# Transformer layer: gated convolution and latent attention mixers, convolutional FFN, embedding gate

A Trainium2 kernel in Tile, and a series of changes to it. Each change is traced through the code, then its result is given.

The kernel runs one layer over 1024 positions, with features on the partitions and positions on the free axis. Most matmul operands are split into F32R high and low parts, and, outside the attention-weighted sum, three of the four part products are summed in PSUM; the wide projections use seven half-size block products per pair of weight tiles (`first_row` and `pair`). Most of SBUF is divided into 51 numbered slots, many handed out by `Ring` objects, and asking for a slot with another dtype opens a new tile under the same tag. Weights arrive by DMA in `raws` slots, are split on the Scalar engine with Vector or GpSimd into `wblk` or named slots, and feed TensorE, while longer-lived results are spilled to DRAM tiles. The order across engines and DMAs comes from semaphores generated out of the recorded reads and writes of each tile.

## The inputs

The reference program's inputs, by name, type and shape:

~~~text
x: float32 [1, 1024, 1024]
p: float32 [1, 1, 1024, 256]
positions: int32 [1, 1024]
g_mix_pre: float32 [1, 1024]
w_in: float32 [1, 1024, 4256]
conv_a_w: float32 [1, 3, 512]
w_a_out: float32 [1, 512, 1024]
g_q_lat: float32 [1, 384]
w_q_up: float32 [1, 384, 768]
g_kv_lat: float32 [1, 256]
w_kv_up: float32 [1, 256, 1024]
w_b_out: float32 [1, 512, 1024]
w_o: float32 [1, 1024, 1024]
g_mix_post: float32 [1, 1024]
g_ffn_pre: float32 [1, 1024]
w_ffn_up: float32 [1, 1024, 5632]
conv_ffn_w: float32 [1, 3, 5632]
b_ffn_conv: float32 [1, 5632]
w_ffn_down: float32 [1, 2816, 1024]
g_ffn_post: float32 [1, 1024]
w_ple_proj: float32 [1, 256, 1024]
w_ple_gate: float32 [1, 1024, 1024]
g_ple_post: float32 [1, 1024]
~~~

## The kernel

This version passes the check below.

~~~python
import math
from contextlib import ExitStack
import concourse.bass as bass
import concourse.tile as tile
from concourse import bass_utils, mybir
from concourse._compat import with_exitstack
from concourse.masks import make_identity
F32 = mybir.dt.float32
F32R = mybir.dt.float32r
I32 = mybir.dt.int32
AF = mybir.ActivationFunctionType
ALU = mybir.AluOpType
AX = mybir.AxisListType
P = 128
S = 1024
HALF = 512
D = 1024
NH = 8
EPS = 1e-6
SCALE = 96 ** -0.5
NEG = -3.0e38
MAGIC = 12582912.0
NFF = 22
NSLOT = 51
QUADS = (9, 13, 17, 21, 25, 29, 34, 38)
NBLK = 7
INV_2PI_BITS = 0x28BE60DB9391054A
def _turn_parts(n):
    parts = []
    v = INV_2PI_BITS
    top = 62
    for i in range(n):
        lo = top - 12 * (i + 1)
        parts.append(float((v >> lo) & 0xFFF) * 2.0 ** (lo - 64))
    return parts
COL = {}
_n = 0
for _name, _cnt in (
    ("g_mix_pre", 8), ("g_q_lat", 3), ("g_kv_lat", 2), ("g_mix_post", 8), ("g_ffn_pre", 8),
    ("g_ffn_post", 8), ("g_ple_post", 8), ("conv_a", 12), ("conv_f", 132), ("b_f", 44),
    ("inv", 1), ("sign", 1),
):
    COL[_name] = _n
    _n += _cnt
NVEC = _n
class Ring:
    def __init__(self, items):
        self.items = list(items)
        self.n = 0
    def __call__(self):
        self.n += 1
        return self.items[(self.n - 1) % len(self.items)]
    def become(self, items):
        k = self.n % len(self.items)
        old = self.items[k:] + self.items[:k]
        self.items = [i for i in items if i not in old] + [i for i in old if i in items]
        self.n = 0
@with_exitstack
def kernel_body(
    ctx: ExitStack,
    tc: tile.TileContext,
    x: bass.AP,
    p: bass.AP,
    pos: bass.AP,
    vec: bass.AP,
    w_ple: bass.AP,
    w_in: bass.AP,
    w_aout: bass.AP,
    w_q: bass.AP,
    w_k: bass.AP,
    w_v: bass.AP,
    w_bout: bass.AP,
    w_o: bass.AP,
    w_up: bass.AP,
    w_down: bass.AP,
    w_gate: bass.AP,
    out: bass.AP,
):
    nc = tc.nc
    V, G, A = nc.vector, nc.gpsimd, nc.scalar
    cpool = ctx.enter_context(tc.tile_pool(name="const", bufs=1))
    apool = ctx.enter_context(tc.tile_pool(name="slots", bufs=1, reuse_waits="tile"))
    tiny = ctx.enter_context(tc.tile_pool(name="tiny", bufs=4))
    pspool = ctx.enter_context(tc.tile_pool(name="ps", bufs=1, space=bass.MemoryType.PSUM))
    dram = ctx.enter_context(tc.tile_pool(name="dram", bufs=1, space=bass.MemoryType.DRAM))
    psum = pspool.tile([P, 8 * HALF], F32, name="psum")
    held = [(None, None)] * NSLOT
    quad_of = {b + j: (b, j) for b in QUADS for j in range(4)}
    def slot(i, dt):
        b, j = quad_of.get(i, (i, None))
        if held[b][0] != dt:
            n = S if j is None else 4 * S
            held[b] = (dt, apool.tile([P, n], dt, tag=f"s{b}", name=f"s{b}"))
        t = held[b][1]
        return t if j is None else t[:, j * S : (j + 1) * S]
    def several(slots, dt, h):
        b, j = quad_of[slots[0]]
        slot(slots[0], dt)
        v = held[b][1].rearrange("p (k h n) -> p k h n", k=4, h=2)
        return v[:, j : j + len(slots), h, :]
    def f32(i):
        return slot(i, F32)
    def f32r(i):
        return slot(i, F32R)
    def hs(h):
        return slice(h * HALF, (h + 1) * HALF)
    def single(i, h):
        return f32(i)[:, hs(h)]
    def singles(*slots):
        return [(i, h) for i in slots for h in range(2)]
    def parts(i):
        return f32r(i)[:, hs(0)], f32r(i)[:, hs(1)]
    def f(ap):
        return ap.bitcast(F32)
    def bank(i, n=1):
        return psum[:, i * HALF : (i + n) * HALF]
    vecs = cpool.tile([P, NVEC], F32, name="vecs")
    ones = cpool.tile([P, P], F32, name="ones")
    ident = cpool.tile([P, P], F32, name="ident")
    V.memset(ones, 1.0)
    make_identity(nc, ident)
    def col(name, i=0):
        c = COL[name] + i
        return vecs[:, c : c + 1]
    d_e = dram.tile([8, P, S], F32, name="d_e")
    d_l = dram.tile([6, P, S], F32, name="d_l")
    d_yp = dram.tile([4, P, S], F32, name="d_yp")
    d_ya = dram.tile([8, P, S], F32, name="d_ya")
    d_sg = dram.tile([16, P, S], F32, name="d_sg")
    d_h1 = dram.tile([8, P, S], F32, name="d_h1")
    d_z = dram.tile([NFF, P, S], F32, name="d_z")
    d_f = dram.tile([NFF, P, S], F32, name="d_f")
    d_v = dram.tile([NH, P, 8, P], F32, name="d_v")
    d_trig = dram.tile([2, P, P], F32, name="d_trig")
    wblk = Ring(range(NBLK))
    def split(src, hi, lo, eng=None):
        A.copy(hi, src)
        (eng or V).tensor_sub(lo, src, f(hi))
    def block(src, eng=None, dst=None):
        n = src.shape[1]
        hi, lo = parts(wblk() if dst is None else dst)
        split(src, hi[:, :n], lo[:, :n], eng or G)
        return hi, lo
    def wide(src, eng):
        hi, lo = f32r(wblk()), f32r(wblk())
        split(src, hi, lo, eng)
        return [(hi[:, hs(i)], lo[:, hs(i)]) for i in range(2)]
    def load_w(src, raws, cols=1024, dst=(None, None), eng=None):
        raw = f32(raws())
        nc.sync.dma_start(raw[:, :cols], src)
        return [block(raw[:, c : min(c + HALF, cols)], eng, d) for c, d in zip(range(0, cols, HALF), dst)]
    def load_all(w, raws, others):
        where = [None] * NBLK + list(others)
        return [load_w(w[c], raws, dst=where[2 * c : 2 * c + 2]) for c in range(8)]
    def linear(out_ps, w, wc, X, half, cs=None, start=True, stop=True):
        n = len(X)
        cs = cs or slice(0, HALF)
        for a, (pw, px) in enumerate(((0, 0), (1, 0), (0, 1))):
            for k in range(n):
                c = wc + k * P
                nc.tensor.matmul(
                    out_ps,
                    w[c // HALF][pw][:, c % HALF : c % HALF + P],
                    X[k][half][px][:, cs],
                    start=start and a == 0 and k == 0,
                    stop=stop and a == 2 and k == n - 1,
                )
    def rstd(acc, dim, sb, rb, n=HALF):
        nb = n // P
        sums, R = bank(sb)[:, :nb], bank(rb)[:, :n]
        for j in range(nb):
            nc.tensor.matmul(
                sums[:, j : j + 1], acc[:, j * P : (j + 1) * P], ones[:, 0:1], start=True, stop=True
            )
        v, t, r = (tiny.tile([P, 4], F32, tag=f"rs_{x}", name=f"rs_{x}")[:, :nb] for x in "vtr")
        V.tensor_scalar(v, sums, 1.0 / dim, EPS, op0=ALU.mult, op1=ALU.add)
        A.activation(t, v, AF.Sqrt)
        V.reciprocal(r, t)
        V.tensor_mul(t, r, r)
        V.tensor_mul(t, t, v)
        V.tensor_scalar(t, t, -0.5, 1.5, op0=ALU.mult, op1=ALU.add)
        V.tensor_mul(r, r, t)
        for j in range(nb):
            nc.tensor.transpose(R[:, j * P : (j + 1) * P], r[:, j : j + 1].to_broadcast([P, P]), ident)
        return R
    def square_sum(acc, src, accs, sqs):
        n = src.shape[1]
        sq = single(*(accs if acc is None else sqs)())[:, :n]
        A.activation(sq, src, AF.Square)
        if acc is None:
            return sq
        V.tensor_add(acc, acc, sq)
        return acc
    def x_blocks(u, slots):
        names = ("B11", "B21", "B22", "T2", "T3", "T1", "T4")
        where = {n: slots[4 * i : 4 * i + 4] for i, n in enumerate(names)}
        B = {}
        def operand(name, k0, h, n=2):
            B[name] = [parts(i) for i in where[name]]
            if where[name][0] not in quad_of:
                n = 1
            for i in range(0, 4, n):
                if n == 1:
                    split(single(u[k0 + i], h), *B[name][i], V)
                else:
                    to, of = where[name][i : i + n], u[k0 + i : k0 + i + n]
                    split(several(of, F32, h), several(to, F32R, 0), several(to, F32R, 1), V)
        def first():
            operand("B11", 0, 0)
            operand("B21", 4, 0)
        def sub(dst, a, b):
            d, a_, b_ = (several(u[k : k + 4], F32, h) for k, h in (dst, a, b))
            V.tensor_sub(d, a_, b_)
        def second():
            b11, b12, b21, b22 = (0, 0), (0, 1), (4, 0), (4, 1)
            operand("B22", 4, 1)
            sub(b11, b12, b11)
            sub(b12, b22, b12)
            sub(b22, b22, b11)
            operand("T2", 4, 1)
            sub(b21, b21, b22)
        def third():
            operand("T3", 0, 1)
            operand("T1", 0, 0)
            operand("T4", 4, 0)
        return B, first, second, third
    def prod(pt, w, blk):
        for a, (pw, px) in enumerate(((0, 0), (1, 0), (0, 1))):
            for k in range(4):
                nc.tensor.matmul(
                    pt, w[pw][:, k * P : (k + 1) * P], blk[k][px],
                    start=a == 0 and k == 0, stop=a == 2 and k == 3,
                )
    def first_row(src, B, raws, banks, d11, m1, add=False):
        raw = f32(raws())
        nc.sync.dma_start(raw, src)
        w = wide(raw, V)
        b1, b2 = bank(banks()), bank(banks())
        prod(b1, w[0], B["B11"])
        A.copy(m1, b1)
        prod(b2, w[1], B["B21"])
        if add:
            G.tensor_add(d11, d11, m1)
            V.tensor_add(d11, d11, b2)
        else:
            V.tensor_add(d11, b2, m1)
    def pair(src0, src1, B, raws, banks, out0, out1, early=False, hooks=(), add=None):
        r0, r1 = f32(raws()), f32(raws())
        nc.sync.dma_start(r1, src1)
        nc.sync.dma_start(r0, src0)
        d11, d12, d21, d22 = out0[:, hs(0)], out0[:, hs(1)], out1[:, hs(0)], out1[:, hs(1)]
        a11, a12, a21, a22 = r0[:, hs(0)], r0[:, hs(1)], r1[:, hs(0)], r1[:, hs(1)]
        def times(w, name):
            pt = bank(banks())
            prod(pt, w, B[name])
            return pt
        if not early:
            A11, A12 = wide(r0, V)
        A22 = block(a22, G)
        G.tensor_add(a22, a21, a22)
        G.tensor_sub(a21, a11, a21)
        V.tensor_sub(a11, a22, a11)
        V.tensor_sub(a12, a12, a11)
        S2, S4 = wide(r0, V)
        S3, S1 = wide(r1, V)
        m1, u3 = (d12, d21) if add is None else add
        u2 = m1
        if not early:
            A.copy(m1, times(A11, "B11"))
            V.tensor_add(d11, times(A12, "B21"), m1)
        V.tensor_add(u2, times(S2, "T2"), m1)
        V.tensor_add(u3, times(S3, "T3"), u2)
        if add is not None:
            for d, u_ in ((d22, u3), (d21, u3), (d12, u2)):
                G.tensor_add(d, d, u_)
        pt = times(S1, "T1")
        for hook in hooks[:1]:
            hook()
        V.tensor_add(d22, u3 if add is None else d22, pt)
        V.tensor_add(d12, d12, pt)
        V.tensor_add(d21, d21, times(A22, "T4"))
        pt = times(S4, "B22")
        for hook in hooks[1:]:
            hook()
        V.tensor_add(d12, d12, pt)
    raws = Ring([7, 8, 42, 43])
    mm = Ring(range(6))
    SS, RB = 6, 7
    u = [*range(38, 42), *range(34, 38)]
    ps, rw = [f32(raws()) for _ in range(2)], [f32(raws()) for _ in range(2)]
    pX = [[None, None] for _ in range(2)]
    wple = [[None, None] for _ in range(2)]
    def load_p(h):
        for k in range(2):
            nc.sync.dma_start(ps[k][:, hs(h)], p[k * P : (k + 1) * P, hs(h)])
    def load_wple(c, i):
        nc.sync.dma_start(rw[c][:, hs(i)], w_ple[c][:, hs(i)])
    def load_x(h, ks):
        for k in ks:
            nc.sync.dma_start(single(u[k], h), x[k * P : (k + 1) * P, hs(h)])
    def split_p(h):
        for k in range(2):
            pX[k][h] = parts(21 + 2 * h + k)
            split(ps[k][:, hs(h)], *pX[k][h], V)
    load_p(0)
    load_wple(0, 0)
    A.dma_start(vecs, vec)
    load_x(0, range(4))
    load_wple(0, 1)
    load_x(0, range(4, 8))
    load_p(1)
    for i in range(2):
        load_wple(1, i)
    load_x(1, range(8))
    split_p(0)
    for i in range(2):
        wple[0][i] = block(rw[0][:, hs(i)], V if i == 0 else G)
    split_p(1)
    for i in range(2):
        wple[1][i] = block(rw[1][:, hs(i)], G)
    sqs, accs = Ring(singles(44)), Ring(singles(45))
    es = Ring(range(29, 33))
    B, first, second, third = x_blocks(u, [*range(9, 33), *range(38, 42)])
    for h in range(2):
        acc = None
        for k in range(8):
            acc = square_sum(acc, single(u[k], h), accs, sqs)
        R = rstd(acc, D, SS, RB)
        for k in range(8):
            t = single(u[k], h)
            V.scalar_tensor_tensor(t, t, col("g_mix_pre", k), R, op0=ALU.mult, op1=ALU.mult)
        if h == 0:
            first()
        e_ = [f32(es()) for _ in range(4)]
        for hh in range(2):
            for i in range(4):
                pt = bank(mm())
                linear(pt, wple[h], i * 2 * P, pX, hh)
                A.copy(e_[i][:, hs(hh)], pt)
        for i in range(4):
            A.dma_start(d_e[4 * h + i], e_[i])
    wblk.become([*range(NBLK), 33, 50])
    def gate_pair(i, o, o2, early=False, hooks=()):
        pair(w_in[17 + 2 * i], w_in[18 + 2 * i], B, raws, mm, f32(o), f32(o2), early, hooks)
        for j, o_ in enumerate((o, o2)):
            for h in range(2):
                A.activation(single(o_, h), single(o_, h), AF.Sigmoid)
            A.dma_start(d_sg[2 * i + j], f32(o_))
    early, spilled = [47, 48, 45, 49], 2
    NE = len(early) + spilled
    for i in range(NE):
        o = f32(early[(i - NE) % len(early)])
        first_row(w_in[17 + 2 * i], B, raws, mm, o[:, hs(0)], o[:, hs(1)])
        if i < spilled:
            nc.sync.dma_start(d_z[i], o)
    second()
    third()
    others = Ring([44, 46])
    for n, i in enumerate([*range(spilled, NE), *range(spilled)]):
        o = early[n % len(early)]
        if n >= len(early):
            nc.sync.dma_start(f32(o), d_z[i])
        gate_pair(i, o, others(), True)
    def rotary_tables():
        tb = iter(range(11))
        def tt():
            i = next(tb)
            return f32(36 + i // 8)[:, (i % 8) * P : (i % 8 + 1) * P]
        posi = tt().bitcast(I32)
        A.dma_start(posi, pos)
        ang, ahr, al, r1, big, small, y, sn, cs = (tt() for _ in range(9))
        V.tensor_copy(ang, posi)
        V.tensor_scalar_mul(ang, ang, col("inv"))
        ah = tiny.tile([P, P], F32R, name="ah", bufs=1)
        V.tensor_copy(ah, ang)
        V.tensor_copy(ahr, f(ah))
        V.tensor_sub(al, ang, ahr)
        c = _turn_parts(5)
        def frac_of(dst, a, part):
            V.tensor_scalar(r1, a, part, MAGIC, op0=ALU.mult, op1=ALU.add)
            V.tensor_scalar(r1, r1, MAGIC, None, op0=ALU.subtract)
            V.scalar_tensor_tensor(dst, a, part, r1, op0=ALU.mult, op1=ALU.subtract)
        def frac(t_):
            V.tensor_scalar(r1, t_, MAGIC, MAGIC, op0=ALU.add, op1=ALU.subtract)
            V.tensor_sub(t_, t_, r1)
        frac_of(big, ahr, c[0])
        frac(big)
        for a, part in ((ahr, c[1]), (al, c[0])):
            frac_of(y, a, part)
            V.tensor_add(big, big, y)
        frac(big)
        frac_of(small, ahr, c[2])
        frac_of(y, al, c[1])
        V.tensor_add(small, small, y)
        for a, part in ((al, c[2]), (ahr, c[3]), (al, c[3]), (ahr, c[4])):
            V.scalar_tensor_tensor(small, a, part, small, op0=ALU.mult, op1=ALU.add)
        V.tensor_add(big, big, small)
        frac(big)
        V.tensor_scalar(y, big, -1.0, None, op0=ALU.mult)
        V.tensor_max(y, y, big)
        V.tensor_scalar(y, y, -1.0, 0.25, op0=ALU.mult, op1=ALU.add)
        V.tensor_scalar(big, big, 0.49999997, -0.49999997, op0=ALU.min, op1=ALU.max)
        A.activation(sn, big, AF.Sin, scale=2.0 * math.pi)
        A.activation(cs, y, AF.Sin, scale=2.0 * math.pi)
        A.dma_start(d_trig[0], cs)
        A.dma_start(d_trig[1], sn)
    def conv3(dst, src, ws, bias=None):
        w0, w1, w2 = ws
        if bias is None:
            A.activation(dst, src, AF.Copy, scale=w2)
        else:
            A.activation(dst, src, AF.Identity, bias=bias, scale=w2)
        for i, w in ((1, w1), (2, w0)):
            V.scalar_tensor_tensor(dst[:, i:], src[:, : S - i], w, dst[:, i:], op0=ALU.mult, op1=ALU.add)
    for g in range(2):
        ys = [34, 35]
        v, e = f32(47), f32(48)
        for j in range(2):
            ct = 2 * g + j
            pair(w_in[4 + ct], w_in[8 + ct], B, raws, mm, v, e)
            V.tensor_mul(v, v, e)
            conv3(f32(ys[j]), v, [col("conv_a", ct * 3 + i) for i in range(3)])
        if g == 0:
            rotary_tables()
        pair(w_in[2 * g], w_in[2 * g + 1], B, raws, mm, v, e)
        for j, z in ((1, e), (0, v)):
            V.tensor_mul(f32(ys[j]), f32(ys[j]), z)
            A.dma_start(d_yp[2 * g + j], f32(ys[j]))
    outs = Ring([47, 48, 34])
    Rs = {}
    for grp, dim, pairs in (("kv", 256, ((3, 4),)), ("q", 384, ((0, 1), (2, 5)))):
        acc = [None, None]
        for k0, k1 in pairs:
            o = outs(), outs()
            w1 = w_in[12 + k1] if k1 < 5 else w_in[33]
            pair(w_in[12 + k0], w1, B, raws, mm, f32(o[0]), f32(o[1]))
            for k, o_ in zip((k0, k1), o):
                A.dma_start(d_l[k], f32(o_))
                if k < 5:
                    for h in range(2):
                        acc[h] = square_sum(acc[h], single(o_, h), accs, sqs)
        for h in range(2):
            R = rstd(acc[h], dim, SS, RB)
            Rs[grp, h] = single(35 if grp == "kv" else 36, h)
            A.copy(Rs[grp, h], R)
    outs = Ring([47, 48, 34, 44])
    yX = [[None, None] for _ in range(4)]
    w_ao = []
    def mixer_in():
        for k, i in enumerate(range(9, 13)):
            nc.sync.dma_start(f32(i), d_yp[k])
        for k, i in enumerate(range(9, 13)):
            for h in range(2):
                yX[k][h] = parts((25 if h == 0 else 29) + k)
                split(single(i, h), *yX[k][h], V if h else G)
    def mixer_load():
        w_ao.append(load_w(w_aout[len(w_ao)], raws))
    for i in range(NE, 8):
        gate_pair(i, outs(), outs(), hooks=(mixer_in, mixer_load) if i == 7 else ())
    raws = Ring([7, 8])
    wblk.become(range(NBLK))
    lraw = Ring([46, 45, 47])
    lops = Ring([*range(9, 17), 48, 49])
    sas = Ring([40, 41])
    vss = Ring([17, 18])
    lX = [[None, None] for _ in range(5)]
    T = [f32(34), f32(37)]
    qfs, wqs = Ring(singles(45)), Ring([47, 44])
    Qs = Ring([19, 20, 17, 18])
    KE = [[21], [22]]
    KO = [[23, 46], [24]]
    def mixer_out(ft, h):
        pt = bank(mm())
        linear(pt, w_ao[ft // 2], (ft % 2) * 4 * P, yX, h)
        V.tensor_mul(sa[-1][:, hs(h)], sa[-1][:, hs(h)], pt)
        if h:
            A.dma_start(d_ya[ft], sa[-1])
    def latent(k, grp, g, i):
        l = f32(lraw())
        nc.sync.dma_start(l, d_l[k])
        for h in range(2):
            t = l[:, hs(h)]
            V.scalar_tensor_tensor(t, t, col(g, i), Rs[grp, h], op0=ALU.mult, op1=ALU.mult)
            lX[k][h] = parts(lops())
            split(t, *lX[k][h], G)
    def rotary_key():
        trig, kr = f32(38), f32(39)
        for g in range(8):
            src = d_trig[g // 2 % 2].rearrange("(b f) c -> f b c", f=16)
            nc.sync.dma_start(trig[g * 16 : (g + 1) * 16, :].rearrange("f (b c) -> f b c", b=8), src)
        nc.sync.dma_start(kr, d_l[5])
        V.tensor_scalar_mul(trig, trig, col("sign"))
        V.tensor_mul(kr, kr, trig)
        for odd, t in enumerate(T):
            a, z = (0, 64) if odd else (64, 0)
            V.tensor_scalar_mul(t[a : a + 64], trig[a : a + 64], SCALE)
            G.memset(t[z : z + 64], SCALE)
        for a in range(0, P, 64):
            A.copy(trig[a : a + 32], kr[a + 32 : a + 64])
            A.copy(trig[a + 32 : a + 64], kr[a : a + 32])
        G.tensor_add(kr, kr, trig)
        for slots, a in ((KE, 64), (KO, 0)):
            for h in range(2):
                for i in slots[h]:
                    hi, lo = parts(i)
                    split(kr[a : a + 64, hs(h)], hi[a : a + 64], lo[a : a + 64])
    def value(tt_):
        pt = bank(mm())
        h, o = tt_ // 4, (tt_ % 4) * P
        n = 0
        for part, pw in ((0, 0), (0, 1), (1, 0)):
            for k in range(2):
                nc.tensor.matmul(
                    pt, lX[3 + k][h][part][:, o : o + P], wv[k][pw], start=n == 0, stop=n == 5,
                )
                n += 1
        vs = f32r(vss()).rearrange("p (a b d) -> p a b d", b=2, d=P)
        src = pt.rearrange("p (a b d) -> p a b d", b=2, d=64)
        for i, (hi_, lo_) in enumerate(((0, 64), (64, 0))):
            split(src[:, :, i, :], vs[:, :, i, hi_ : hi_ + 64], vs[:, :, i, lo_ : lo_ + 64])
        nc.sync.dma_start(
            d_v[:, :, tt_, :].rearrange("h p d -> p h d"), f(vs.rearrange("p a b d -> p (a b) d"))
        )
    wq = {}
    def query_load(hd):
        if hd < NH:
            raw = single(7, hd % 2)[:, :384]
            nc.sync.dma_start(raw, w_q[hd])
            wq[hd] = [block(raw, None, wqs())]
    def query(hd, h, banks):
        if hd == NH:
            return
        pt = bank(banks())
        linear(pt, wq[hd], 0, lX[0:3], h)
        t = single(*qfs())
        V.tensor_mul(t, pt, T[hd % 2][:, hs(h)])
        q = Qs()
        split(t, *parts(q), G)
        Q[hd, h] = q
    def key(pr, h, banks):
        if pr == NH // 2:
            return
        pt = bank(banks())
        linear(pt, wk, pr * 2 * P, lX[3:5], h)
        for odd, slots in enumerate((KE[h], KO[h])):
            i = slots[pr % len(slots)]
            a = 64 * odd
            hi, lo = parts(i)
            split(pt[a : a + 64], hi[a : a + 64], lo[a : a + 64])
            K[2 * pr + odd, h] = i
    Q, K = {}, {}
    for k in (3, 4):
        latent(k, "kv", "g_kv_lat", k - 3)
    wv = load_w(w_v, raws, dst=(44, 45))
    sa = []
    extra = {
        2: lambda: [latent(k, "q", "g_q_lat", k) for k in range(3)],
        4: rotary_key,
        13: lambda: key(0, 0, mm),
        14: lambda: [query(0, h, mm) for h in range(2)],
    }
    extra.update({5 + t: (lambda t=t: value(t)) for t in range(8)})
    for n in range(16):
        if n % 4 == 0 and n < 12:
            mixer_load()
        if n % 2 == 0:
            sa.append(f32(sas()))
            nc.sync.dma_start(sa[-1], d_sg[n // 2])
        mixer_out(n // 2, n % 2)
        if n == 3:
            wk = load_w(w_k, raws, dst=(50, 33))
        if n == 11:
            query_load(0)
        if n in extra:
            extra[n]()
    oX = [[None, None] for _ in range(4)]
    mX = [[None, None] for _ in range(8)]
    oslots = range(25, 33)
    zt = [parts(42), parts(43)]
    vts = Ring([0, 1])
    prr = Ring([5, 8, 38, 39, 40, 41])
    tts = Ring([4, 2, 3, 6])
    ops = Ring(singles(35) + [(36, 0)])
    obs = Ring([f32(36)[:, HALF + i * 256 : HALF + (i + 1) * 256] for i in range(2)])
    sbk, tpb, pob = Ring(range(4)), Ring([4, 5, 6]), Ring([7])
    for pair_ in zt:
        for t in pair_:
            G.memset(f(t[:, 256:384]), 0.0)
    def scores(hd, b):
        prs = []
        for i in (2 * b, 2 * b + 1):
            n = P * (i + 1)
            if n > HALF and sbk.n % 2:
                sbk()
            st_ = bank(sbk(), 2 if n > HALF else 1)
            if n > HALF:
                sbk()
            h, o = i // 4, (i % 4) * P
            q = parts(Q[hd, h])
            for part_q, part_k in ((0, 0), (0, 1), (1, 0)):
                for kh in range((n + HALF - 1) // HALF):
                    lo_ = kh * HALF
                    w_ = max(min(n - lo_, HALF), 256)
                    nc.tensor.matmul(
                        st_[:, lo_ : lo_ + w_],
                        q[part_q][:, o : o + P],
                        parts(K[hd, kh])[part_k][:, 0:w_],
                        start=part_q == 0 and part_k == 0,
                        stop=part_q == 1,
                    )
            V.memset(st_[0:64, n - 64 : n], NEG)
            nm, sm, ri = (tiny.tile([P, 1], F32, tag=x_, name=x_) for x_ in ("nm", "sm", "ri"))
            V.reduce_max(nm, st_[:, 0:n], axis=AX.X, negate=True)
            pr = f32(prr())
            A.activation(pr[:, 0:n], st_[:, 0:n], AF.Exp, bias=nm, accum_out=sm)
            V.reciprocal(ri, sm)
            (V if n <= 256 else G).tensor_scalar(pr[:, 0:n], pr[:, 0:n], ri, 1.0, op0=ALU.mult, op1=ALU.mult)
            prs.append(pr)
        return prs
    def weighted(hd, b, prs, vt, o):
        po = bank(pob())
        def times_v(kp, th, tl):
            for kk in range(2):
                kt = 2 * kp + kk
                for t_, part in ((th, 0), (tl, 1)):
                    nc.tensor.matmul(
                        po[:, 0:256], vt[:, kt, :], t_[:, kk * 256 : (kk + 1) * 256],
                        start=kt == 0 and part == 0, stop=kt == 2 * b + 1 and part == 1,
                    )
        for kp in range(b + 1):
            pt = bank(tpb())
            for kk in range(2):
                kt = 2 * kp + kk
                for qi in range(2):
                    c0 = (kk * 2 + qi) * P
                    if kt <= 2 * b + qi:
                        nc.tensor.transpose(pt[:, c0 : c0 + P], prs[qi][:, kt * P : (kt + 1) * P], ident)
            if kp == b:
                th, tl = zt[b % 2]
                split(pt[:, 0:256], th[:, 0:256], tl[:, 0:256])
                split(pt[:, 384:512], th[:, 384:512], tl[:, 384:512])
            else:
                th, tl = parts(tts())
                split(pt, th, tl)
            if kp:
                times_v(kp - 1, *z)
            z = th, tl
        times_v(b, *z)
        oh = obs()
        a, z = (64, 0) if hd % 2 else (0, 64)
        A.copy(oh[a : a + 64], po[z : z + 64, 0:256])
        V.tensor_add(o[b // 2][a : a + 64, (b % 2) * 256 : (b % 2 + 1) * 256], po[a : a + 64, 0:256], oh[a : a + 64])
    steps = [(hd, b) for hd in range(NH) for b in range(4)]
    nxt = scores(0, 0)
    for n, (hd, b) in enumerate(steps):
        if b == 0:
            query_load(hd + 1)
            vt = f32r(vts()).rearrange("p (t d) -> p t d", d=P)
            nc.sync.dma_start(f(vt), d_v[hd])
            if hd % 2 == 0:
                key(hd // 2, 1, tpb)
                opair = [single(*ops()) for h in range(2)]
        prs, nxt = nxt, scores(*steps[n + 1]) if n + 1 < len(steps) else None
        if b == 1 and hd % 2:
            key((hd + 1) // 2, 0, tpb)
        if b in (1, 2):
            query(hd + 1, b - 1, tpb)
        weighted(hd, b, prs, vt, opair)
        if b == 3 and hd % 2:
            for h in range(2):
                oX[hd // 2][h] = parts(oslots[hd - 1 + h])
                split(opair[h], *oX[hd // 2][h])
    mm = Ring(range(4))
    mg = Ring(range(42, 51))
    for ft in range(8):
        if ft % 2 == 0:
            w = load_w(w_bout[ft // 2], raws)
        ya, sb = f32(mg()), f32(mg())
        nc.sync.dma_start(ya, d_ya[ft])
        nc.sync.dma_start(sb, d_sg[8 + ft])
        for h in range(2):
            ya_, sb_ = ya[:, hs(h)], sb[:, hs(h)]
            pt = bank(mm())
            linear(pt, w, (ft % 2) * 4 * P, oX, h)
            V.tensor_mul(sb_, sb_, pt)
            V.tensor_add(ya_, ya_, sb_)
            mX[ft][h] = parts(9 + 8 * h + ft)
            split(ya_, *mX[ft][h])
    u = [*range(38, 42), *range(34, 38)]
    wos = load_all(w_o, raws, range(25, 34))
    sqs, accs, sqs2, accs2 = (Ring(singles(i)) for i in (46, 47, 48, 49))
    xrs = Ring(singles(42, 43))
    sbk, rbk = Ring([4, 5, 6]), Ring([7])
    B, first, second, third = x_blocks(u, [*range(9, 33), *range(38, 42)])
    for h in range(2):
        acc = None
        for ft in range(8):
            pt = bank(mm())
            linear(pt, wos[ft], 0, mX, h)
            A.copy(single(u[ft], h), pt)
            acc = square_sum(acc, pt, accs, sqs)
        R = rstd(acc, D, sbk(), rbk())
        acc = None
        for k in range(8):
            xr = single(*xrs())
            nc.sync.dma_start(xr, x[k * P : (k + 1) * P, hs(h)])
            y = single(u[k], h)
            V.scalar_tensor_tensor(y, y, col("g_mix_post", k), R, op0=ALU.mult, op1=ALU.mult)
            (G if k % 2 else V).tensor_add(y, y, xr)
            nc.sync.dma_start(d_h1[k, :, hs(h)], y)
            acc = square_sum(acc, y, accs2, sqs2)
        R = rstd(acc, D, sbk(), rbk())
        for k in range(8):
            y = single(u[k], h)
            V.scalar_tensor_tensor(y, y, col("g_ffn_pre", k), R, op0=ALU.mult, op1=ALU.mult)
        if h == 0:
            first()
        else:
            second()
    wblk.become([*range(NBLK), 45, 50])
    zs, ts_ = [34, 35, 36, 37], Ring([48, 49])
    tps = Ring([4, 6])
    early = [44, 33, 46, 47]
    spilled = 8
    NE = len(early) + spilled
    for j in range(NE):
        z0 = f32(early[(j - NE) % len(early)])
        first_row(w_up[j], B, raws, mm, z0[:, hs(0)], z0[:, hs(1)])
        if j < spilled:
            nc.sync.dma_start(d_z[j], z0)
    third()
    raws = Ring([7, 8, 42, 43])
    mm = Ring(range(4))
    free = [*zs]
    with_, without = [*range(spilled, NE), *range(spilled)], [*range(NE, NFF)]
    order = [j for two in zip(with_, without) for j in two] + with_[len(without):]
    for j in order:
        if j in without:
            z0 = free.pop(0)
        elif j >= spilled:
            z0 = early[j - spilled]
        else:
            z0 = free.pop(0)
            nc.sync.dma_start(f32(z0), d_z[j])
        z1 = free.pop(0)
        free += [z0, z1]
        pair(w_up[j], w_up[NFF + j], B, raws, mm, f32(z0), f32(z1), j < NE)
        cv = []
        for z, ti in ((z0, j), (z1, NFF + j)):
            t = bank(tps(), 2)
            conv3(t, f32(z), [col("conv_f", ti * 3 + i) for i in range(3)], col("b_f", ti))
            cv.append(t)
        fo = f32(ts_())
        A.activation(fo, cv[0], AF.Gelu_apprx_tanh)
        V.tensor_mul(fo, fo, cv[1])
        nc.sync.dma_start(d_f[j], fo)
    mm = Ring(range(6))
    raws = Ring([7, 8])
    wblk.become(range(NBLK))
    yacc = [i for two in zip(free[:4], free[4:]) for i in two]
    extra = [42, 43, 48, 49]
    m1s = [single(*i) for i in singles(45, 50)]
    plans = (
        (range(9, 13), range(13, 17), [21, 25, 29, 38, 17, 0, 9]),
        (range(13, 17), range(21, 25), [25, 38, 17, 0, 9, 29, 13]),
    )
    u3s = singles(24)
    for g, (u0, u1, starts) in enumerate(plans):
        u = [*u0, *u1]
        for k in range(8):
            nc.sync.dma_start(f32(u[k]), d_f[8 * g + k])
        B, first, second, third = x_blocks(u, [i for a in starts for i in (range(a, a + 4) if a else extra)])
        first()
        for i in range(4):
            d11 = single(yacc[2 * i], 0)
            first_row(w_down[8 * g + 2 * i], B, raws, mm, d11, m1s[i] if g else single(yacc[2 * i], 1), bool(g))
        second()
        third()
        for i in range(4):
            w0 = 8 * g + 2 * i
            pair(
                w_down[w0], w_down[w0 + 1], B, raws, mm, f32(yacc[2 * i]), f32(yacc[2 * i + 1]), True,
                add=(m1s[i], single(*u3s[i % 2])) if g else None,
            )
    fops = [[*range(25, 29), 38, 39], [*range(29, 33), 17, 18]]
    fraw = Ring(singles(21, 22, 23))
    fX = [[None, None] for _ in range(6)]
    for h in range(2):
        for k in range(6):
            raw = single(*fraw())
            nc.sync.dma_start(raw, d_f[16 + k, :, hs(h)])
            fX[k][h] = parts(fops[h][k])
            split(raw, *fX[k][h], V if h else G)
    def down(fX, w, h, o):
        pt = bank(mm())
        n = len(fX)
        linear(pt, w, (o % (8 // n)) * n * P, fX, h)
        y = single(yacc[o], h)
        V.tensor_add(y, y, pt)
    fs = ((16, fX[:4]), (20, fX[4:]))
    hrs = Ring(singles(24, 21))
    sqs, sqs2, accs = Ring(singles(48)), Ring(singles(49)), Ring(singles(50))
    hX = [[None, None] for _ in range(8)]
    hslots = range(9, 17), [*range(17, 21), *range(38, 42)]
    SS, RB = 6, 7
    def second_residual(h):
        acc = None
        for k in range(8):
            acc = square_sum(acc, single(yacc[k], h), accs, sqs)
        R = rstd(acc, D, SS, RB)
        for k in range(8):
            hr = single(*hrs())
            nc.sync.dma_start(hr, d_h1[k, :, hs(h)])
            y = single(yacc[k], h)
            V.scalar_tensor_tensor(y, y, col("g_ffn_post", k), R, op0=ALU.mult, op1=ALU.mult)
            (G if k % 2 else V).tensor_add(hr, hr, y)
            hX[k][h] = parts(hslots[h][k])
            split(hr, *hX[k][h], V if k % 2 else G)
    for h in range(2):
        for c, fX_ in fs:
            n = 8 // len(fX_)
            for c_ in range(8 // n):
                w = load_w(w_down[c + c_], raws)
                for o in range(c_ * n, (c_ + 1) * n):
                    down(fX_, w, h, o)
        second_residual(h)
    mm = Ring(range(4))
    sbk, rbk = Ring([4, 5, 6]), Ring([7])
    ers, ors = Ring(singles(22, 23)), Ring(singles(42, 24, 21, 7, 8))
    wgs = load_all(w_gate, raws, [*range(25, 29), 43, *range(29, 33)])
    for h, o, n in ((0, 0, 512), (1, 0, 256), (1, 256, 256)):
        acc = None
        cs = slice(o, o + n)
        base = h * HALF + o
        for ft in range(8):
            er = single(*ers())[:, :n]
            nc.sync.dma_start(er, d_e[ft, :, base : base + n])
            pt = bank(mm())[:, :n]
            linear(pt, wgs[ft], 0, hX, h, cs)
            g_ = single(yacc[ft], h)[:, cs]
            A.activation(g_, pt, AF.Sigmoid)
            V.tensor_mul(g_, g_, er)
            acc = square_sum(acc, g_, accs, sqs2)
        R = rstd(acc, D, sbk(), rbk(), n)
        for k in range(8):
            o_ = single(*ors())[:, :n]
            g_ = single(yacc[k], h)[:, cs]
            hi, lo = hX[k][h]
            G.tensor_add(o_, f(hi[:, cs]), f(lo[:, cs]))
            V.scalar_tensor_tensor(g_, g_, col("g_ple_post", k), R, op0=ALU.mult, op1=ALU.mult)
            (G if k in (0, 2, 4) else V).tensor_add(o_, o_, g_)
            (nc.sync if k % 2 else A).dma_start(out[k * P : (k + 1) * P, base : base + n], o_)
_INV_FREQ_BITS = [
    0x3F800000, 0x3F0FF59A, 0x3EA1E89B, 0x3E361887, 0x3DCCCCCD, 0x3D6655C2, 0x3D0186E3, 0x3C91AD39,
    0x3C23D70A, 0x3BB8449C, 0x3B4F3E38, 0x3AE91528, 0x3A83126F, 0x3A136A16, 0x39A5CB60, 0x393A7753,
]
def _layout(inputs):
    import numpy as np
    a = {k: np.asarray(v) for k, v in inputs.items()}
    def blocks(w, per):
        K, Fo = w.shape
        t = w.reshape(K // P, P, Fo // P // per, per, P).transpose(2, 1, 3, 0, 4)
        return np.ascontiguousarray(t).reshape(Fo // P // per, P, per * K)
    def cols(v):
        return v.reshape(-1, P).T
    def cols3(w):
        return w.reshape(3, -1, P).transpose(2, 1, 0).reshape(P, -1)
    def swapped(w):
        return np.concatenate([w, w[..., 16:], w[..., :16]], axis=-1)
    w_in = a["w_in"][0]
    w_q = a["w_q_up"][0].reshape(384, 8, 96)
    nope, rot = w_q[:, :, :64], swapped(w_q[:, :, 64:])
    w_q = np.concatenate(
        [np.concatenate([(nope, rot), (rot, nope)][i % 2], axis=2)[:, i] for i in range(8)], axis=1
    )
    w_kv = a["w_kv_up"][0].reshape(256, 8, 128)
    down = a["w_ffn_down"][0]
    w_kr = np.tile(swapped(w_in[:, 2176:2208]), 2)
    inv = np.array(_INV_FREQ_BITS, np.uint32).view(np.float32)
    sign = np.array([1.0] * 32 + [-1.0] * 16 + [1.0] * 16, np.float32)
    vec = np.concatenate(
        [
            cols(a["g_mix_pre"][0]), cols(a["g_q_lat"][0]), cols(a["g_kv_lat"][0]), cols(a["g_mix_post"][0]),
            cols(a["g_ffn_pre"][0]), cols(a["g_ffn_post"][0]), cols(a["g_ple_post"][0]),
            cols3(a["conv_a_w"][0]), cols3(a["conv_ffn_w"][0]), cols(a["b_ffn_conv"][0]),
            np.tile(inv, 8)[:, None], np.tile(sign, 2)[:, None],
        ],
        axis=1,
    )
    return {
        "x": a["x"][0].T,
        "p": a["p"][0, 0].T,
        "pos": np.repeat(a["positions"].reshape(8, P), 16, axis=0),
        "vec": vec,
        "w_ple": blocks(a["w_ple_proj"][0], 4),
        "w_in": np.concatenate([blocks(w_in[:, :2176], 1), blocks(w_in[:, 2208:], 1), blocks(w_kr, 1)], axis=0),
        "w_aout": blocks(a["w_a_out"][0], 2),
        "w_q": blocks(w_q, 1),
        "w_k": blocks(w_kv[:, :, :64].reshape(256, 512), 4)[0],
        "w_v": w_kv[:, :, 64:].reshape(2, P, 512).transpose(1, 0, 2).reshape(P, 1024),
        "w_bout": blocks(a["w_b_out"][0], 2),
        "w_o": blocks(a["w_o"][0], 1),
        "w_up": blocks(a["w_ffn_up"][0], 1),
        "w_down": np.concatenate(
            [blocks(down[:1024], 1), blocks(down[1024:2048], 1), blocks(down[2048:2560], 2), blocks(down[2560:], 4)],
            axis=0,
        ),
        "w_gate": blocks(a["w_ple_gate"][0], 1),
    }
_INS = [
    "x", "p", "pos", "vec", "w_ple", "w_in", "w_aout", "w_q", "w_k", "w_v", "w_bout", "w_o",
    "w_up", "w_down", "w_gate",
]
_OUTS = [((1024, 1024), "float32")]
def kernel(**inputs):
    import numpy as _np
    import concourse.bacc as _bacc
    import concourse.tile as _tile
    from concourse import mybir as _mybir
    from concourse.bass_utils import run_bass_kernel_spmd as _run
    inputs = _layout(inputs)
    nc = _bacc.Bacc("TRN2", target_bir_lowering=False, num_devices=1)
    arrays, args = {}, []
    for name in _INS:
        a = _np.ascontiguousarray(inputs[name])
        arrays[f"in_{name}_dram"] = a
        args.append(nc.dram_tensor(f"in_{name}_dram", a.shape, _mybir.dt.from_np(a.dtype), kind="ExternalInput").ap())
    for i, (shape, dtype) in enumerate(_OUTS):
        dt = _mybir.dt.from_np(_np.dtype(dtype))
        args.append(nc.dram_tensor(f"out_{i}_dram", shape, dt, kind="ExternalOutput").ap())
    with _tile.TileContext(nc, schedule_with_timeline_sim=True) as tc:
        kernel_body(tc, *args)
    r = _run(nc, [arrays], core_ids=[0])
    got = r.results[0]["out_0_dram"]
    return _np.ascontiguousarray(got.T).reshape(1, 1024, 1024)
~~~

## The check

Each version is built for the chip and then run in the instruction-level simulator with its race detector on. The run must end, and the outputs must be finite and agree with the reference within bounds. A version can fail by a data race (a PSUM bank conflict among them), a semaphore race, a deadlock, NaN or inf, wrong values, a read of memory that it has not written, or a refusal by the build. The simulator fills memory that was never written with NaN and refuses most reads of bytes that still belong to an earlier tile. Tile gives a tile its slot at its first write; tiles of one tag take their slots in the order in which the code first writes them, while other ready work may be reordered; a deadlock over slots is found when the kernel is built.

## Change 1, to the kernel above

~~~diff
--- before.py
+++ after.py
@@ -194,7 +194,7 @@
     def x_blocks(u, slots):
         names = ("B11", "B21", "B22", "T2", "T3", "T1", "T4")
         where = {n: slots[4 * i : 4 * i + 4] for i, n in enumerate(names)}
-        B = {}
+        B, t4 = {}, []
         def operand(name, k0, h, n=2):
             B[name] = [parts(i) for i in where[name]]
             if where[name][0] not in quad_of:
@@ -210,7 +210,7 @@
             operand("B21", 4, 0)
         def sub(dst, a, b):
             d, a_, b_ = (several(u[k : k + 4], F32, h) for k, h in (dst, a, b))
-            V.tensor_sub(d, a_, b_)
+            return V.tensor_sub(d, a_, b_)
         def second():
             b11, b12, b21, b22 = (0, 0), (0, 1), (4, 0), (4, 1)
             operand("B22", 4, 1)
@@ -218,11 +218,12 @@
             sub(b12, b22, b12)
             sub(b22, b22, b11)
             operand("T2", 4, 1)
-            sub(b21, b21, b22)
+            t4.append(sub(b21, b21, b22))
         def third():
-            operand("T3", 0, 1)
-            operand("T1", 0, 0)
-            operand("T4", 4, 0)
+            with tc.issue_after(t4[0].ins):
+                operand("T3", 0, 1)
+                operand("T1", 0, 0)
+                operand("T4", 4, 0)
         return B, first, second, third
     def prod(pt, w, blk):
         for a, (pw, px) in enumerate(((0, 0), (1, 0), (0, 1))):
@@ -718,7 +719,7 @@
         else:
             second()
     wblk.become([*range(NBLK), 45, 50])
-    zs, ts_ = [34, 35, 36, 37], Ring([48, 49])
+    free = [48, 49, 34, 35, 36, 37]
     tps = Ring([4, 6])
     early = [44, 33, 46, 47]
     spilled = 8
@@ -731,34 +732,34 @@
     third()
     raws = Ring([7, 8, 42, 43])
     mm = Ring(range(4))
-    free = [*zs]
     with_, without = [*range(spilled, NE), *range(spilled)], [*range(NE, NFF)]
-    order = [j for two in zip(with_, without) for j in two] + with_[len(without):]
+    order = [j for two in zip(without, with_) for j in two] + with_[len(without):]
     for j in order:
-        if j in without:
-            z0 = free.pop(0)
-        elif j >= spilled:
+        if spilled <= j < NE:
             z0 = early[j - spilled]
         else:
             z0 = free.pop(0)
-            nc.sync.dma_start(f32(z0), d_z[j])
+            if j < NE:
+                nc.sync.dma_start(f32(z0), d_z[j])
         z1 = free.pop(0)
-        free += [z0, z1]
         pair(w_up[j], w_up[NFF + j], B, raws, mm, f32(z0), f32(z1), j < NE)
         cv = []
         for z, ti in ((z0, j), (z1, NFF + j)):
             t = bank(tps(), 2)
             conv3(t, f32(z), [col("conv_f", ti * 3 + i) for i in range(3)], col("b_f", ti))
             cv.append(t)
-        fo = f32(ts_())
+        fo = f32(free[0])
         A.activation(fo, cv[0], AF.Gelu_apprx_tanh)
         V.tensor_mul(fo, fo, cv[1])
         nc.sync.dma_start(d_f[j], fo)
+        free = [*free[1:], z0, z1, free[0]]
     mm = Ring(range(6))
     raws = Ring([7, 8])
     wblk.become(range(NBLK))
+    extra = [i for i in free if i not in quad_of][-2:]
+    free = [i for i in free if i not in extra]
     yacc = [i for two in zip(free[:4], free[4:]) for i in two]
-    extra = [42, 43, 48, 49]
+    extra = [42, 43, *extra]
     m1s = [single(*i) for i in singles(45, 50)]
     plans = (
         (range(9, 13), range(13, 17), [21, 25, 29, 38, 17, 0, 9]),
@@ -771,11 +772,13 @@
             nc.sync.dma_start(f32(u[k]), d_f[8 * g + k])
         B, first, second, third = x_blocks(u, [i for a in starts for i in (range(a, a + 4) if a else extra)])
         first()
+        raws = Ring([7, 8])
         for i in range(4):
             d11 = single(yacc[2 * i], 0)
             first_row(w_down[8 * g + 2 * i], B, raws, mm, d11, m1s[i] if g else single(yacc[2 * i], 1), bool(g))
         second()
         third()
+        raws = Ring([7, 8, 22, 23] if g else [7, 8, 45, 50])
         for i in range(4):
             w0 = 8 * g + 2 * i
             pair(
@@ -783,7 +786,7 @@
                 add=(m1s[i], single(*u3s[i % 2])) if g else None,
             )
     fops = [[*range(25, 29), 38, 39], [*range(29, 33), 17, 18]]
-    fraw = Ring(singles(21, 22, 23))
+    fraw = Ring(singles(21))
     fX = [[None, None] for _ in range(6)]
     for h in range(2):
         for k in range(6):
@@ -799,7 +802,7 @@
         V.tensor_add(y, y, pt)
     fs = ((16, fX[:4]), (20, fX[4:]))
     hrs = Ring(singles(24, 21))
-    sqs, sqs2, accs = Ring(singles(48)), Ring(singles(49)), Ring(singles(50))
+    sqs, sqs2, accs = Ring(singles(extra[2])), Ring(singles(extra[3])), Ring(singles(50))
     hX = [[None, None] for _ in range(8)]
     hslots = range(9, 17), [*range(17, 21), *range(38, 42)]
     SS, RB = 6, 7
~~~

The change queues the Vector instructions of `third()` behind the last subtraction of `second()`, rotates the FFN's `z` and `fo` slots through one `free` list that later gives `yacc` and `extra`, and resets `raws` around the down-projection pairs. Two things are to be checked: whether `free` never hands out a slot whose contents are still needed, and whether `raws` uses 45, 50, 22 and 23 only while `m1s` and `u` do not need them.

`free` starts as `[48, 49, 34, 35, 36, 37]`; the products kept for `j` 8 to 11 lie in 44, 33, 46 and 47. Those join only through `free = [*free[1:], z0, z1, free[0]]`, after their own `pair`. `fo` is `free[0]` once `z1` is popped, and `z0` is out of `free` by then, so the three differ. Four early trips grow the list from 6 to 10, ending as 48, 49, 33, 34, 44, 47, 35, 36, 37, 46. `extra` takes 47 and 46, `yacc` the other eight, so none serves both.

In group 0, `first_row` puts `m1` in `single(yacc[2 * i], 1)`, so 45 and 50 can carry weights. In group 1, `raws = Ring([7, 8])` keeps `first_row` off them while `m1s` fills them; `pair` then loads 7, 8, 22 and 23. Slots 22 and 23 were `u[5]` and `u[6]`, last read in `third()`; no operand of that plan starts at 21, and `u3s` uses 24. Every reuse follows the earlier readers in the code, so the recorded dependencies make it wait. The edges of `tc.issue_after` also point back to earlier code, so they add no cycle.

Verdict: it passes the check.

Result: the version passed the check.

## Change 2, to the kernel above

~~~diff
--- before.py
+++ after.py
@@ -776,6 +776,7 @@
             first_row(w_down[8 * g + 2 * i], B, raws, mm, d11, m1s[i] if g else single(yacc[2 * i], 1), bool(g))
         second()
         third()
+        raws = Ring([7, 8, 22, 23] if g else [7, 8, 45, 50])
         for i in range(4):
             w0 = 8 * g + 2 * i
             pair(
~~~

The change rebinds `raws` to a four-slot Ring, ending in 45 and 50 or in 22 and 23, before each group's down-projection `pair` calls. Two things are to be checked: whether slots 22 and 23 hold no part of `u` still to be read when the second group's `pair` loads them, and whether the `m1s` values in slots 45 and 50 stay intact from `first_row` until `pair` reads them.

In the second group `u` is slots 13 to 16 and 21 to 24, so 22 and 23 are `u[5]` and `u[6]`. Their last reads are in `second()` and `third()`, traced before the new line, and no operand of that plan starts at 21. The weight loads write the same F32 tile and wait for those reads, so this place holds.

`m1s` is the halves (45, 0), (45, 1), (50, 0), (50, 1). The rebinding stands after `first_row`, so group 1's `first_row` calls still draw from `[7, 8, 45, 50]`. Group 0's `pair` calls made eight draws, so the next four are 7, 8, 45, 50. Trips 0 and 1 copy products into slot 45; trip 2's `nc.sync.dma_start(raw, src)` then covers all of it, and trip 3 does the same to slot 50 and `m1s[2]`.

The tile is shared, so each load is only ordered behind the copies. For `i` 0 to 2, `V.tensor_add(u2, times(S2, "T2"), m1)` adds raw weights in place of the product, and `d12`, `d21` and `d22` come out wrong.

Verdict: it gives wrong values.

Result: the version gave wrong values.

~~~text
output 0 (1, 1024, 1024): relative error 1.665e-01 (under 2e-2 is asked for); farthest at (0, 599, 706): 4.1967267990112305 for 1.2008626461029053
~~~

## Change 3, on top of change 1

~~~diff
--- before.py
+++ after.py
@@ -778,7 +778,6 @@
             first_row(w_down[8 * g + 2 * i], B, raws, mm, d11, m1s[i] if g else single(yacc[2 * i], 1), bool(g))
         second()
         third()
-        raws = Ring([7, 8, 22, 23] if g else [7, 8, 45, 50])
         for i in range(4):
             w0 = 8 * g + 2 * i
             pair(
~~~

The change removes the line that widened `raws` to four slots, so the down-projection `pair` calls load their weights through slots 7 and 8 alone. Two things are to be checked: whether each load into slots 7 and 8 is ordered after the last read of the weights they held, and whether slots 22, 23, 45 and 50 hold what their later users expect without the removed loads.

In each group `raws = Ring([7, 8])` now serves four `first_row` draws and eight `pair` draws: twelve loads, six per slot. Both slots stay F32, so every load writes the same tile. A load's readers are the splits in `wide` and `block` and in-place sums such as `G.tensor_sub(a21, a11, a21)`, all traced before that slot's next load; `prod` reads its weights only from F32R copies in `wblk` slots. The next load waits for those readers on their engines. The Trainium skill's page "DMA: Bandwidth & Descriptors" says a shared queue alone would not order dependent DMAs.

Group 0 keeps its `m1` in `single(yacc[2 * i], 1)`. Group 1's `A.copy(m1, b1)` fills all four halves of 45 and 50 before `pair` adds to them. Slot 50 later serves `accs`, written first by `A.activation(sq, src, AF.Square)`. Slots 22 and 23 receive `d_f` rows as `u[5]` and `u[6]`, then `d_e` rows through `ers`, each by a DMA ahead of its reader. Every user fills its own slot.

Verdict: it passes the check.

Result: the version passed the check.

## Change 4, to the kernel above

~~~diff
--- before.py
+++ after.py
@@ -458,7 +458,7 @@
     for i in range(NE, 8):
         gate_pair(i, outs(), outs(), hooks=(mixer_in, mixer_load) if i == 7 else ())
     raws = Ring([7, 8])
-    wblk.become(range(NBLK))
+    wblk.items = list(range(NBLK))
     lraw = Ring([46, 45, 47])
     lops = Ring([*range(9, 17), 48, 49])
     sas = Ring([40, 41])
@@ -717,7 +717,7 @@
             first()
         else:
             second()
-    wblk.become([*range(NBLK), 45, 50])
+    wblk.items += [45, 50]
     zs, ts_ = [34, 35, 36, 37], Ring([48, 49])
     tps = Ring([4, 6])
     early = [44, 33, 46, 47]
~~~

The change replaces two `wblk.become` calls with direct edits of `wblk.items`, so the count `wblk.n` is kept and the slot order is not rotated. Two things are to be checked: whether the blocks of `w_ao[0]` stay intact until their last `linear` while later `mixer_load` calls take slots, and whether slots 45 and 50 hold nothing still needed when `wblk` next returns them.

Since the nine-item ring `[33, 50, 4, 5, 6, 0, 1, 2, 3]` was set, six `first_row` calls drew 12 slots, six early pairs 30 and eleven full pairs 77. Draws 120 and 121, by the hook's `mixer_load`, gave `w_ao[0]` slots 4 and 5. With seven items, 121 % 7 is 2, so `w_ao[1]` takes 2 and 3 on trip 0, `w_ao[2]` takes 4 and 5 on trip 4, and `w_ao[3]` takes 6 and 0 on trip 8. `mixer_out(n // 2, n % 2)` reads `w_ao[0]` on trips 0 to 3, so trip 4's writes come after its last `linear` and wait for it.

Six draws here, eight for `w_bout` and seven for `w_o` bring `n` to 142. With nine items 142 % 9 is 7, so 45 and 50 come next. Their last holder is `mg`: 45 at `ft` 1 and 6, 50 at `ft` 4, all read before `load_all(w_o, raws, range(25, 34))`. The `w_o` part works in 42, 43 and 46 to 49, so nothing in 45 or 50 is still wanted.

Verdict: it passes the check.

Result: the version passed the check.
